# Transformer block with windowed attention, gated convolution branch and squared-ReLU MLP

A Trainium2 kernel in Tile, and a series of changes to it. Each change is traced through the code, then its result is given.

The kernel holds activations transposed, splits the float32 operands of the projection and MLP matmuls into a float32r high and low part, and sums three products in PSUM. After start, the dense work (input projections, output projection, MLP chunks) is written as generators; those up to the first MLP chunk are chained, and SCHED interleaves the chain's steps with the attention units, each traced as attn_a, attn_b and attn_c. The convolutions run on the vector engine at a late priority and leave their sums in "y" tiles, which ln normalises; ln and norm_attn write the "mix" tiles that out reads. Tile pools with fixed slot counts per tag hold all buffers: a tile gets its slot at its first write, in the order the code writes that tag, and gives it back after its last access. Data dependencies between engines are tracked from the traced accesses.

## The inputs

The reference program's inputs, by name, type and shape:

~~~text
x: float32 [1, 1024, 1024]
rel_bias: float32 [32, 8]
norm_mix_g: float32 [1, 1024]
w_in: float32 [1, 1024, 1792]
q_norm_g: float32 [1, 64]
k_norm_g: float32 [1, 64]
sinks: float32 [1, 8]
conv_w: float32 [1, 31, 512]
conv_b: float32 [1, 512]
conv_ln_g: float32 [1, 512]
conv_ln_b: float32 [1, 512]
attn_out_g: float32 [1, 512]
conv_out_g: float32 [1, 512]
w_out: float32 [1, 1024, 1024]
norm_mlp_g: float32 [1, 1024]
w_mlp_up: float32 [1, 1024, 4096]
w_mlp_down: float32 [1, 4096, 1024]
~~~

## The kernel

This version passes the check below.

~~~python
import math
from contextlib import ExitStack
import numpy as np
import concourse.bacc as bacc
import concourse.bass as bass
import concourse.tile as tile
from concourse import mybir
from concourse.bass_utils import run_bass_kernel_spmd
from concourse.masks import make_identity
F32 = mybir.dt.float32
F32R = mybir.dt.float32r
AF = mybir.ActivationFunctionType
ALU = mybir.AluOpType
AX = mybir.AxisListType
P = 128
T = 1024
D = 1024
KC = D // P
HT = 512
NB = T // P
DFF = 4096
NF = DFF // P
TAPS = 31
PAD = TAPS - 1
CC = 512
NCT = CC // P
EPS = 1e-6
NEG = -1e30
FC = 2
POOL_EVERY = 100
BOOST = 1500
LAG_C = 4
N0 = 1
ORDER = "u1,u2,u3,k,q0,v,q1,q2,q3"
SCHED = "16,u,2,u,2,u,1,u,1,L,u,1,u,1,u,u,u,u,u,u,2,u,1,u,1,u,1,u,1,u,1,u,1,u,1,u"
LO0 = "pool"
LO1 = "vector"
PV_NMIX, PV_NMLP, PV_CW, PV_CB, PV_LG, PV_LB, PV_AG, PV_CG, PV_QG, PV_KG, PV_SINK, PV_N = (
    0, 8, 16, 140, 144, 148, 152, 156, 160, 161, 162, 170)
class Builder:
    def __init__(self, ctx, tc, io):
        self.tc = tc
        self.nc = tc.nc
        self.io = io
        e = ctx.enter_context
        self.cp = e(tc.tile_pool(name="cp", bufs=1))
        self.wp = e(tc.tile_pool(name="wp", bufs=3))
        self.ap = e(tc.tile_pool(name="ap", bufs=16))
        self.mp = e(tc.tile_pool(name="mp", bufs=1))
        self.sp = e(tc.tile_pool(name="sp", bufs=2))
        self.ps = e(tc.tile_pool(name="ps", bufs=1, space=bass.MemoryType.PSUM))
        self.dp = e(tc.tile_pool(name="dp", bufs=1, space=bass.MemoryType.DRAM))
        self.uid = 0
        self.y = {}
    def nm(self, s):
        self.uid += 1
        return f"{s}_{self.uid}"
    def psum(self, tag):
        n = {"mm": 3, "sc": 2, "tr": 2, "o": 1}[tag]
        return self.ps.tile([P, 512], F32, tag=tag, name=self.nm(tag), bufs=n)
    def a4(self, dtype, name, shape=(P, 1024)):
        return self.ap.tile(list(shape), dtype, tag="a", name=self.nm(name), bufs=16)
    def tmp(self, name, shape=(P, 1024), dtype=F32):
        return self.mp.tile(list(shape), dtype, tag="t", name=self.nm(name), bufs=8)
    def half(self, name, tag="sq", bufs=3):
        return self.sp.tile([P, HT], F32, tag=tag, name=self.nm(name), bufs=bufs)
    def small(self, name, cols, bufs=4):
        return self.sp.tile([P, cols], F32, tag=f"{name}_{cols}", name=self.nm(name), bufs=bufs)
    def dma(self, out, in_):
        self.nc.sync.dma_start(out, in_)
    def chain(self, gens):
        for g in gens:
            for _ in g:
                yield True
    def run(self, gen):
        for _ in gen:
            self.flush()
    def flush(self):
        while self.bg_step(1):
            pass
    def bg_step(self, n):
        for _ in range(n):
            if not self.bg:
                return False
            with self.tc.high_priority(BOOST):
                if next(self.bg[0], None) is None:
                    self.bg.pop(0)
        return True
    def load_w(self, src):
        raw = self.wp.tile([P, 1024], F32, tag="raw", name=self.nm("raw"), bufs=3)
        self.dma(raw, src)
        return raw
    def split_w(self, raw, eng, down=False):
        nc = self.nc
        if down:
            hi, lo = self.a4(F32R, "dh"), self.a4(F32R, "dl")
            nc.scalar.copy(hi, raw)
            eng.tensor_tensor(lo, raw, hi.bitcast(F32), ALU.subtract)
            return hi, lo
        hi = self.wp.tile([P, 1024], F32R, tag="hi", name=self.nm("whi"), bufs=2)
        lo = self.wp.tile([P, 1024], F32R, tag="lo", name=self.nm("wlo"), bufs=2)
        nc.scalar.copy(hi, raw)
        eng.tensor_tensor(lo, raw, hi.bitcast(F32), ALU.subtract)
        return hi, lo
    def plan_w(self, seq):
        self.wseq = seq
        self.wraw = []
        self.wsp = []
    def load_to(self, k):
        while len(self.wraw) < min(k + 1, len(self.wseq)):
            self.wraw.append(self.load_w(self.wseq[len(self.wraw)][0]))
    def split_to(self, k):
        while len(self.wsp) < min(k + 1, len(self.wseq)):
            i = len(self.wsp)
            self.load_to(i)
            self.wsp.append(self.split_w(self.wraw[i], *self.wseq[i][1:]))
    def next_w(self, ahead=1):
        k = self.wk
        self.wk += 1
        self.split_to(k)
        self.load_to(k + 3)
        self.split_to(k + ahead)
        return self.wsp[k]
    def mm3k(self, ps, w, x, kc, first, last):
        nc = self.nc
        ws = slice(kc * P, (kc + 1) * P)
        xh, xl = x
        nc.tensor.matmul(ps, w[0][:, ws], xh, start=first, stop=False)
        nc.tensor.matmul(ps, w[0][:, ws], xl, start=False, stop=False)
        nc.tensor.matmul(ps, w[1][:, ws], xh, start=False, stop=last)
    def mm3(self, ps, w, xs):
        for kc, x in enumerate(xs):
            self.mm3k(ps, w, x, kc, kc == 0, kc == len(xs) - 1)
    def rsqrt(self, out, in_, scale, cols):
        nc = self.nc
        t = self.small("rs", cols)
        nc.vector.tensor_scalar(t, in_, scale, EPS, ALU.mult, ALU.add)
        nc.gpsimd.tensor_tensor(out, t, self.mhalf[:, :cols], ALU.pow)
    def hs(self, h):
        return slice(h * HT, (h + 1) * HT)
    def build(self):
        nc, io = self.nc, self.io
        cp = self.cp
        self.pv = cp.tile([P, PV_N], F32, tag="pv", name="pv")
        nc.scalar.dma_start(self.pv, io["pv"])
        wi, wo = io["w_in"], io["w_out"]
        pl, ve = nc.gpsimd, nc.vector
        names = ORDER.split(",")
        win = {"k": [12], "v": [13], **{f"q{j}": [8 + j] for j in range(4)}, **{f"u{j}": [2 * j, 2 * j + 1] for j in range(4)}}
        lo0, lo1 = ({"pool": pl, "vector": ve}[n] for n in (LO0, LO1))
        nch = NF // FC
        mlp_order = [(c, (0,)) for c in range(N0)] + [(c, (0, 1)) for c in range(N0, nch)] + [(c, (1,)) for c in range(N0)]
        def mw(c):
            return [e for f in range(c * FC, c * FC + FC) for e in ((io["w_up"][f], pl), (io["w_down"][f], pl, True))]
        self.plan_w([(wi[0], ve), (wi[1], ve)] + [(wi[i], pl) for n in names for i in win[n]]
                    + [(wo[m], lo0) for m in range(8)] + [w for c, _ in mlp_order[:N0] for w in mw(c)]
                    + [(wo[m], lo1) for m in range(8)] + [w for c, _ in mlp_order[N0:] for w in mw(c)])
        self.wk = 0
        self.load_to(0)
        self.xraw = []
        for kc in range(KC):
            raw = self.tmp("xraw")
            self.dma(raw, io["xT"][kc * P:(kc + 1) * P, :])
            self.xraw.append(raw)
        self.load_to(2)
        self.ones = cp.tile([P, P], F32, tag="ones", name="ones")
        nc.vector.memset(self.ones, 1.0)
        self.mhalf = cp.tile([P, 16], F32, tag="mhalf", name="mhalf")
        nc.vector.memset(self.mhalf, -0.5)
        self.bones = cp.tile([P, 2], F32, tag="bones", name="bones")
        nc.vector.memset(self.bones, 0.0)
        nc.vector.memset(self.bones[0:64, 0:1], 1.0)
        nc.vector.memset(self.bones[64:128, 1:2], 1.0)
        self.ident = cp.tile([P, P], F32, tag="ident", name="ident")
        make_identity(nc, self.ident)
        warm = cp.tile([P, 1], F32, tag="warm", name="warm")
        nc.scalar.activation(warm, self.mhalf[:, 0:1], AF.Sigmoid)
        self.start()
        self.mix = {}
        self.bg = []
        self.rq_done = set()
        self.build_bias()
        self.qkv_begin()
        self.X = {}
        self.x1g = {}
        self.sumsq = {}
        self.exp_after = None
        self.last_exp = None
        make = {"k": lambda: self.qkv(4), "v": lambda: self.qkv(5), **{f"q{j}": (lambda j=j: self.qkv(j)) for j in range(4)},
                **{f"u{j}": (lambda j=j: self.ug(j)) for j in range(4)}}
        dense = [make[n]() for n in names]
        dense.append(self.out(0))
        for c, hh in mlp_order[:N0]:
            dense.append(self.chunk(c, hh, False))
        dense = self.chain(dense)
        units = [(j, 2 * h + i) for h in range(2) for j in range(4) for i in range(2)]
        st = {}
        n = len(units)
        i = 0
        for tok in SCHED.split(","):
            if tok == "L":
                self.bg.append(self.ln(0))
            elif tok != "u":
                for _ in range(int(tok)):
                    next(dense, None)
                    self.flush()
                continue
            else:
                with self.tc.high_priority(BOOST):
                    if 0 <= i - 1 < n:
                        self.attn_b(st[i - 1])
                    if 0 <= i - LAG_C < n:
                        self.attn_c(st[i - LAG_C])
                    if i < n:
                        st[i] = self.attn_a(*units[i])
                if i - LAG_C == n // 2 - 1:
                    self.bg.append(self.norm_attn(0))
                i += 1
            self.flush()
        assert i == n + LAG_C
        self.run(dense)
        self.bg.append(self.norm_attn(1))
        self.bg.append(self.ln(1))
        self.flush()
        for _ in self.out(1):
            pass
        k = N0
        for c, hh in mlp_order[N0:]:
            last = [h for h in hh if c == (nch - 1 if h == 0 or N0 == 0 else N0 - 1)]
            for _ in self.chunk(c, hh, True, last):
                pass
    def start(self):
        nc = self.nc
        self.hg = [None] * NCT
        self.split_to(0)
        w0 = self.wsp[0]
        self.xg = []
        pss = [self.psum("mm") for _ in range(2)]
        acc = [None, None]
        for kc in range(KC):
            raw = self.xraw[kc]
            hi, lo = self.a4(F32R, "xh"), self.a4(F32R, "xl")
            g = self.pv[:, PV_NMIX + kc:PV_NMIX + kc + 1]
            nc.scalar.activation(hi, raw, AF.Copy, scale=g)
            nc.vector.scalar_tensor_tensor(lo, raw, g, hi.bitcast(F32), ALU.mult, ALU.subtract)
            self.xg.append((hi, lo))
            for h in range(2):
                self.mm3k(pss[h], w0, (hi[:, self.hs(h)], lo[:, self.hs(h)]), kc, kc == 0, kc == KC - 1)
        self.split_to(1)
        w1 = self.wsp[1]
        self.load_to(3)
        rbc = self.cp.tile([P, 1024], F32, tag="rbc", name="rbc")
        for kc in range(KC):
            raw = self.xraw[kc]
            if kc == 0:
                nc.gpsimd.tensor_tensor(rbc, raw, raw, ALU.mult)
            elif kc < 3:
                nc.gpsimd.tensor_tensor(raw, raw, raw, ALU.mult)
                nc.gpsimd.tensor_tensor(rbc, rbc, raw, ALU.add)
            else:
                nc.scalar.square(raw, raw)
                if kc > 3:
                    nc.vector.tensor_tensor(self.xraw[3], self.xraw[3], raw, ALU.add)
        u, gs = self.hg_tile(0), []
        for h in range(2):
            nc.scalar.copy(u[:, self.hs(h)], pss[h])
        self.r = self.cp.tile([P, NB], F32, tag="r", name="r")
        self.rbc = rbc
        with self.tc.high_priority(BOOST):
            nc.vector.tensor_tensor(rbc, rbc, self.xraw[3], ALU.add)
            ps = self.psum("o")
            for b in range(NB):
                bs = slice(b * P, (b + 1) * P)
                nc.tensor.matmul(ps[:, b:b + 1], rbc[:, bs], self.ones[:, 0:1], start=True, stop=True)
            self.rsqrt(self.r, ps[:, :NB], 1.0 / D, NB)
            for h in range(2):
                nc.scalar.copy(rbc[:, self.hs(h)], self.bcast_ps(self.r[:, 4 * h:4 * h + 4]))
        for h in range(2):
            ps = self.psum("mm")
            self.mm3(ps, w1, self.xsl(h))
            g = self.half("g", "xr", 2)
            gs.append(g)
            nc.scalar.copy(g, ps)
        self.wk = 2
        self.split_to(2)
        with self.tc.high_priority(BOOST):
            self.hglu(0, u, gs, nc.vector)
    def xsl(self, h):
        return [(a[:, self.hs(h)], b[:, self.hs(h)]) for a, b in self.xg]
    def bcast_ps(self, col):
        ps = self.psum("tr")
        for i in range(4):
            self.nc.tensor.matmul(ps[:, i * P:(i + 1) * P], col[:, i:i + 1].broadcast_to([P, P]), self.ident,
                                  start=True, stop=True)
        return ps
    def hg_tile(self, ct):
        hg = self.mp.tile([P, PAD + T], F32, tag="hg", name=self.nm("hg"), bufs=4)
        self.nc.gpsimd.memset(hg[:, 0:PAD], 0.0)
        self.hg[ct] = hg
        return hg[:, PAD:PAD + T]
    def hglu(self, ct, u, gs, eng):
        nc = self.nc
        for h in range(2):
            cs = self.hs(h)
            g = gs[h]
            eng.tensor_tensor(g, g, self.rbc[:, cs], ALU.mult)
            nc.scalar.activation(g, g, AF.Sigmoid)
            eng.tensor_tensor(u[:, cs], u[:, cs], self.rbc[:, cs], ALU.mult)
            eng.tensor_tensor(u[:, cs], u[:, cs], g, ALU.mult)
        for h in range(2):
            self.conv(ct, h)
    def ug(self, ct):
        nc = self.nc
        u, gs = self.hg_tile(ct), []
        for i in range(2):
            w = self.next_w()
            for h in range(2):
                ps = self.psum("mm")
                self.mm3(ps, w, self.xsl(h))
                if i == 0:
                    t = u[:, self.hs(h)]
                else:
                    t = self.half("g", "xr", 2)
                    gs.append(t)
                nc.scalar.copy(t, ps)
                if i == 1 and h == 1:
                    self.hglu(ct, u, gs, nc.gpsimd)
                yield True
    def conv(self, ct, h):
        nc = self.nc
        p0 = self.tc.cur_priority
        self.tc.cur_priority = 100000 + (h * NCT + ct) * 1000
        y = self.mp.tile([P, HT], F32, tag="y", name=self.nm("y"), bufs=8)
        self.y[ct, h] = y
        for k in range(TAPS):
            src = self.hg[ct][:, h * HT + k:h * HT + k + HT]
            w = self.pv[:, PV_CW + ct * TAPS + k:PV_CW + ct * TAPS + k + 1]
            if k == 0:
                nc.vector.tensor_scalar(y, src, w, self.pv[:, PV_CB + ct:PV_CB + ct + 1], ALU.mult, ALU.add)
            else:
                nc.vector.scalar_tensor_tensor(y, src, w, y, ALU.mult, ALU.add)
        self.tc.cur_priority = p0
    def qkv_begin(self):
        nc = self.nc
        self.Q = [self.mp.tile([P, 4, HT], F32, tag="Q", name=self.nm("Q"), bufs=2) for _ in range(2)]
        self.kh = self.mp.tile([P, 1024], F32, tag="f", name="kh", bufs=4)
        self.vraw = self.tmp("vraw")
        self.rq = self.cp.tile([P, 4, NB, 2], F32, tag="rq", name="rq")
        self.rk = self.cp.tile([P, NB, 2], F32, tag="rk", name="rk")
        self.r2 = self.cp.tile([P, NB, 2], F32, tag="r2", name="r2")
        rb = self.r.unsqueeze(2).broadcast_to([P, NB, 2])
        nc.vector.tensor_tensor(self.r2, rb, rb, ALU.mult)
    def qkv(self, j):
        nc = self.nc
        w = self.next_w()
        sqs = []
        for h in range(2):
            cs = self.hs(h)
            ps = self.psum("mm")
            self.mm3(ps, w, self.xsl(h))
            dst = self.Q[h][:, j] if j < 4 else (self.kh[:, cs] if j == 4 else self.vraw[:, cs])
            nc.scalar.copy(dst, ps)
            if j != 5:
                sq = self.half("sq")
                nc.scalar.square(sq, ps)
                sqs.append(sq)
            if h == 1:
                self.bg.append(self.v_tok() if j == 5 else self.qk_stats(j, sqs))
            yield True
    def qk_stats(self, j, sqs):
        nc = self.nc
        st = self.psum("tr")
        for b in range(NB):
            i = b % 4
            nc.tensor.matmul(st[:, 2 * b:2 * b + 2], sqs[b // 4][:, i * P:(i + 1) * P], self.bones, start=True, stop=True)
        stv = st[:, :2 * NB].rearrange("p (b g) -> p b g", g=2)
        t = self.small("qst", 2 * NB, 2)
        tv = t.rearrange("p (b g) -> p b g", g=2)
        nc.vector.tensor_tensor(tv, stv, self.r2, ALU.mult)
        nc.vector.tensor_scalar(t, t, 1.0 / 64, EPS, ALU.mult, ALU.add)
        nc.gpsimd.tensor_tensor(t, t, self.mhalf, ALU.pow)
        yield True
        rb = self.r.unsqueeze(2).broadcast_to([P, NB, 2])
        if j < 4:
            nc.vector.scalar_tensor_tensor(self.rq[:, j], tv, 1.0 / math.sqrt(64.0), rb, ALU.mult, ALU.mult)
            self.rq_done.add(j)
            return
        nc.vector.tensor_tensor(self.rk, tv, rb, ALU.mult)
        for h in range(2):
            ps = self.psum("tr")
            cols = self.half("kc")
            nc.vector.tensor_copy(cols.rearrange("p (b g d) -> p b g d", b=4, g=2),
                                  self.rk[:, 4 * h:4 * h + 4, :].unsqueeze(3).broadcast_to([P, 4, 2, 64]))
            for i in range(4):
                nc.tensor.matmul(ps[:, i * P:(i + 1) * P], cols[:, i * P:(i + 1) * P], self.ident, start=True, stop=True)
            yield True
            cs = self.hs(h)
            nc.vector.scalar_tensor_tensor(self.kh[:, cs], self.kh[:, cs], self.qkg, ps, ALU.mult, ALU.mult)
    def v_tok(self):
        nc = self.nc
        self.v = self.mp.tile([P, NB, P], F32, tag="f", name="v", bufs=4)
        for h in range(2):
            ps = self.psum("tr")
            for i in range(4):
                b = 4 * h + i
                nc.tensor.transpose(ps[:, i * P:(i + 1) * P], self.vraw[:, b * P:(b + 1) * P], self.ident)
            for i in range(4):
                b = 4 * h + i
                nc.scalar.activation(self.v[:, b, :], ps[:, i * P:(i + 1) * P], AF.Copy, scale=self.r[:, b:b + 1])
            yield True
    def build_bias(self):
        nc, io = self.nc, self.io
        self.qkg = self.cp.tile([P, 1], F32, tag="qkg", name="qkg")
        self.nsink = self.cp.tile([P, 4, 2, 2], F32, tag="nsink", name="nsink")
        sk = self.pv[:, PV_SINK:PV_SINK + 8].rearrange("p (g j) -> p j g", g=2)
        for b2 in range(2):
            nc.vector.tensor_scalar(self.nsink[:, :, b2, :], sk, -1.0, None, ALU.mult)
        nc.vector.tensor_tensor(self.qkg, self.pv[:, PV_QG:PV_QG + 1], self.pv[:, PV_KG:PV_KG + 1], ALU.mult)
        rb = self.cp.tile([32, 8], F32, tag="rb", name="rb")
        b1 = self.half("rb")
        oh, e = b1[0:32, 0:128], b1[0:8, 128:512]
        nc.scalar.dma_start(rb, io["rel_bias"])
        nc.scalar.dma_start(oh, io["onehot"])
        ps = self.psum("o")
        nc.tensor.matmul(ps[0:8, 0:P], rb, oh, start=True, stop=True)
        nc.vector.memset(e, NEG)
        nc.vector.tensor_copy(e[:, 128:256], ps[0:8, 0:P])
        scr = self.dp.tile([8, P, 384], F32, name="escr")
        nc.scalar.dma_start(scr, e.unsqueeze(1).broadcast_to([8, P, 384]))
        self.bias = []
        for g in range(2):
            bt = self.mp.tile([P, 4, 256], F32, tag="f", name=self.nm("bias"), bufs=4)
            base = scr[4 * g:4 * g + 4]
            src = bass.AP(base.tensor, base.offset + 127, [[383, P], [P * 384, 4], [1, 256]])
            nc.scalar.dma_start(bt, src)
            self.bias.append(bt)
    def attn_a(self, j, bp):
        nc = self.nc
        u = dict(j=j, bp=bp)
        u["s"] = s = self.tmp("s", (P, 4, 256))
        u["mx"] = mx = self.small("mx", 4)
        for g in range(2):
            gp = slice(64 * g, 64 * g + 64)
            psv = self.psum("sc").rearrange("p (b w) -> p b w", b=2)
            for b2 in range(2):
                b = 2 * bp + b2
                W = P if b == 0 else 2 * P
                k0 = (b + 1) * P - W
                nc.tensor.matmul(psv[:, b2, 256 - W:], self.Q[b // 4][gp, j, b % 4 * P:(b % 4 + 1) * P], self.kh[gp, k0:k0 + W],
                                 start=True, stop=True)
            for b2 in range(2):
                b = 2 * bp + b2
                W = P if b == 0 else 2 * P
                sl = s[:, 2 * b2 + g, 256 - W:]
                nc.scalar.activation(sl, psv[:, b2, 256 - W:], AF.Copy, scale=self.rq[:, j, b, g:g + 1])
                nc.vector.tensor_tensor_reduce(sl, sl, self.bias[g][:, j, 256 - W:], 1.0, NEG,
                                               ALU.add, ALU.max, mx[:, 2 * b2 + g:2 * b2 + g + 1])
        return u
    def attn_b(self, u):
        nc = self.nc
        s, j, bp = u["s"], u["j"], u["bp"]
        ns = self.nsink[:, j].rearrange("p b g -> p (b g)")
        nm, es, den, rd = (self.small(x, 4) for x in ("nm", "es", "den", "rd"))
        nc.vector.scalar_tensor_tensor(nm, u["mx"], -1.0, ns, ALU.mult, ALU.min)
        nc.vector.tensor_tensor(es, nm, ns, ALU.subtract)
        for i in range(4):
            lo = P if bp == 0 and i < 2 else 0
            with ExitStack() as c:
                if self.exp_after is not None:
                    c.enter_context(self.tc.issue_after(self.exp_after))
                nc.scalar.activation(s[:, i, lo:], s[:, i, lo:], AF.Exp, bias=nm[:, i:i + 1], accum_out=den[:, i:i + 1])
        self.last_exp = nc.scalar.activation(es, es, AF.Exp).ins
        nc.vector.tensor_tensor(den, den, es, ALU.add)
        nc.vector.reciprocal(rd, den)
        if bp == 0:
            nc.gpsimd.tensor_tensor(s[:, 0:2, P:], s[:, 0:2, P:], rd[:, 0:2].unsqueeze(2).broadcast_to([P, 2, P]), ALU.mult)
            nc.gpsimd.tensor_tensor(s[:, 2:4, :], s[:, 2:4, :], rd[:, 2:4].unsqueeze(2).broadcast_to([P, 2, 256]), ALU.mult)
        else:
            nc.gpsimd.tensor_tensor(s, s, rd.unsqueeze(2).broadcast_to([P, 4, 256]), ALU.mult)
    def attn_c(self, u):
        nc = self.nc
        s, j, bp = u["s"], u["j"], u["bp"]
        po = self.psum("o")
        pT = self.tmp("pT", (P, 2, HT))
        for c in range(2):
            ps = self.psum("tr")
            i0 = 2 if bp == 0 and c == 0 else 0
            for i in range(i0, 4):
                nc.tensor.transpose(ps[:, i * P:(i + 1) * P], s[:, i, c * P:(c + 1) * P], self.ident)
            nc.scalar.copy(pT[:, c, i0 * P:], ps[:, i0 * P:])
        for b2 in range(2):
            b = 2 * bp + b2
            for g in range(2):
                gp = slice(64 * g, 64 * g + 64)
                i = 2 * b2 + g
                c0 = 1 if b == 0 else 0
                for c in range(c0, 2):
                    nc.tensor.matmul(po[gp, b2 * P:(b2 + 1) * P], self.v[:, b - 1 + c, gp], pT[:, c, i * P:(i + 1) * P],
                                     start=c == c0, stop=c == 1)
        nc.scalar.copy(self.Q[bp // 2][:, j, bp % 2 * 256:(bp % 2 + 1) * 256], po[:, :2 * P])
    def norm_half(self, h, srcs, goff, kc0):
        nc = self.nc
        acc = self.half("nacc")
        for j, s in enumerate(srcs):
            if j == 0:
                nc.scalar.square(acc, s)
            else:
                sq = self.half("sq")
                nc.scalar.square(sq, s)
                nc.vector.tensor_tensor(acc, acc, sq, ALU.add)
        yield True
        ps = self.psum("tr")
        for i in range(4):
            nc.tensor.matmul(ps[:, i:i + 1], acc[:, i * P:(i + 1) * P], self.ones[:, 0:1], start=True, stop=True)
        rc = self.small("rc", 4)
        self.rsqrt(rc, ps[:, 0:4], 1.0 / 512, 4)
        yield True
        rb = self.bcast_ps(rc)
        for j, s in enumerate(srcs):
            nc.vector.scalar_tensor_tensor(s, s, self.pv[:, goff + j:goff + j + 1], rb, ALU.mult, ALU.mult)
            mt = self.a4(F32R, "mix", (P, 2, HT))
            self.mix[kc0 + j, h] = (mt[:, 0, :], mt[:, 1, :])
            nc.scalar.copy(mt[:, 0, :], s)
            nc.gpsimd.tensor_tensor(mt[:, 1, :], s, mt[:, 0, :].bitcast(F32), ALU.subtract)
        yield True
    def norm_attn(self, h):
        return self.norm_half(h, [self.Q[h][:, j] for j in range(4)], PV_AG, 0)
    def ln(self, h):
        nc = self.nc
        zs = []
        for i in range(4):
            if i % 2 == 0:
                zt = self.tmp("z", (P, 2, CC))
            ps = self.psum("mm")
            for ct in range(NCT):
                nc.tensor.transpose(ps[:, ct * P:(ct + 1) * P], self.y[ct, h][:, i * P:(i + 1) * P], self.ident)
            st = self.small("bn", 6)
            nc.vector.bn_stats(st, ps)
            mv = self.small("mv", 2)
            nc.vector.bn_aggr(mv, st)
            rs = self.small("rs1", 1)
            self.rsqrt(rs, mv[:, 1:2], 1.0, 1)
            nc.vector.tensor_scalar(zt[:, i % 2, :], ps, mv[:, 0:1], rs, ALU.subtract, ALU.mult)
            zs.append(zt[:, i % 2, :])
            yield True
        cts = []
        for ct in range(NCT):
            ps = self.psum("mm")
            for i in range(4):
                nc.tensor.transpose(ps[:, i * P:(i + 1) * P], zs[i][:, ct * P:(ct + 1) * P], self.ident)
            c = self.y[ct, h]
            with ExitStack() as es:
                if self.last_exp is not None:
                    es.enter_context(self.tc.issue_after(self.last_exp))
                silu = nc.scalar.activation(c, ps, AF.Silu, scale=self.pv[:, PV_LG + ct:PV_LG + ct + 1],
                                            bias=self.pv[:, PV_LB + ct:PV_LB + ct + 1]).ins
            if ct == NCT - 1:
                self.exp_after = silu
            cts.append(c)
            if ct % 2 == 1:
                yield True
        yield from self.norm_half(h, cts, PV_CG, 4)
    def out(self, h):
        nc = self.nc
        xq = self.mp.tile([P, 4, HT], F32, tag="Q", name=self.nm("Xq"), bufs=2)
        acc = self.rbc[:, self.hs(h)]
        for m in range(KC):
            w = self.next_w()
            xr = self.half("xr", "xr", 2)
            self.dma(xr, self.io["xT"][m * P:(m + 1) * P, self.hs(h)])
            ps = self.psum("mm")
            self.mm3(ps, w, [self.mix[kc, h] for kc in range(KC)])
            X = xq[:, m] if m < 4 else self.mp.tile([P, HT], F32, tag="y", name=self.nm("X"), bufs=8)
            self.X[m, h] = X
            nc.vector.tensor_tensor(X, ps, xr, ALU.add)
            if h == 0:
                xx = self.a4(F32R, "x1g", (P, 2, HT))
            else:
                xx = self.mp.tile([P, 2, HT], F32R, tag="hg" if m < 4 else "f", name=self.nm("x1g"), bufs=4)
            hi, lo = xx[:, 0], xx[:, 1]
            self.x1g[m, h] = (hi, lo)
            g = self.pv[:, PV_NMLP + m:PV_NMLP + m + 1]
            nc.scalar.activation(hi, X, AF.Copy, scale=g)
            nc.vector.scalar_tensor_tensor(lo, X, g, hi.bitcast(F32), ALU.mult, ALU.subtract)
            if m == 0:
                nc.scalar.square(acc, X)
            else:
                sq = self.half("sq")
                nc.scalar.square(sq, X)
                nc.gpsimd.tensor_tensor(acc, acc, sq, ALU.add)
            if m == KC - 1:
                self.sumsq[h] = acc
                self.x1_norm(h)
            yield True
    def x1_norm(self, h):
        nc = self.nc
        acc = self.sumsq[h]
        ps = self.psum("o")
        nc.tensor.matmul(ps, self.ones, acc, start=True, stop=True)
        nc.vector.tensor_scalar(acc, ps, 1.0 / D, EPS, ALU.mult, ALU.add)
        for m in range(KC):
            nc.gpsimd.tensor_tensor(self.X[m, h], self.X[m, h], acc, ALU.mult)
        nc.vector.reciprocal(acc, acc)
    def chunk(self, c, hh, full, last=()):
        nc, io = self.nc, self.io
        wd, at = [], {}
        for f in range(FC):
            w = self.next_w(2 if full else 1)
            wd.append(self.next_w(1))
            for h in hh:
                t = self.tmp("at", (P, 2, HT), F32R)
                at[f, h] = (t[:, 0], t[:, 1])
                ps = self.psum("mm")
                self.mm3(ps, w, [self.x1g[m, h] for m in range(KC)])
                r = self.half("rl")
                nc.scalar.activation(r, ps, AF.Relu)
                a = self.half("a", "xr", 2)
                nc.scalar.square(a, r)
                nc.scalar.copy(t[:, 0], a)
                nc.vector.tensor_tensor(t[:, 1], a, t[:, 0].bitcast(F32), ALU.subtract)
                yield True
        for h in hh:
            cs = self.hs(h)
            for m in range(KC):
                ps = self.psum(("tr", "sc")[m % 2] if full else "mm")
                for f in range(FC):
                    self.mm3k(ps, wd[f], at[f, h], m, f == 0, f == FC - 1)
                X = self.X[m, h]
                nc.vector.tensor_tensor(X, ps, X, ALU.add)
                if h in last:
                    nc.vector.tensor_tensor(X, X, self.rbc[:, cs], ALU.mult)
                    self.dma(io["outT"][m * P:(m + 1) * P, cs], X)
                if m % 4 == 3:
                    yield True
def _bucket(n):
    n = np.asarray(n)
    large = 16 + (np.log(np.maximum(n, 1) / 16) / np.log(128 / 16) * 16).astype(np.int32)
    large = np.minimum(large, 31)
    return np.where(n < 16, n, large).astype(np.int32)
def kernel(x, rel_bias, norm_mix_g, w_in, q_norm_g, k_norm_g, sinks, conv_w, conv_b,
           conv_ln_g, conv_ln_b, attn_out_g, conv_out_g, w_out, norm_mlp_g, w_mlp_up, w_mlp_down):
    a = np.asarray
    x = a(x)
    xT = np.ascontiguousarray(x[0].T)
    def tiles(w, n):
        return np.ascontiguousarray(w.reshape(KC, P, n, P).transpose(2, 1, 0, 3).reshape(n, P, KC * P))
    pair = np.concatenate([np.concatenate([np.arange(j * 64, j * 64 + 64), np.arange((4 + j) * 64, (4 + j) * 64 + 64)])
                           for j in range(4)])
    cols = []
    for ct in range(4):
        cols += [768 + ct * P + np.arange(P), 1280 + ct * P + np.arange(P)]
    cols = np.concatenate(cols + [pair, 512 + np.arange(256)])
    w_in_t = tiles(a(w_in)[0][:, cols], 14)
    w_out0 = a(w_out)[0]
    w_out_t = tiles(np.concatenate([w_out0[:512][pair], w_out0[512:]]), 8)
    w_up_t = tiles(a(w_mlp_up)[0], NF)
    w_dn_t = np.ascontiguousarray(a(w_mlp_down)[0].reshape(NF, P, D))
    def col(v):
        return a(v)[0].reshape(-1, P).T
    cw = a(conv_w)[0].T.reshape(4, P, TAPS).transpose(1, 0, 2).reshape(P, 4 * TAPS)
    pv = np.ascontiguousarray(np.concatenate([
        col(norm_mix_g), col(norm_mlp_g), cw, col(conv_b), col(conv_ln_g), col(conv_ln_b),
        a(attn_out_g)[0][pair].reshape(4, P).T, col(conv_out_g),
        np.concatenate([a(q_norm_g)[0]] * 2)[:, None], np.concatenate([a(k_norm_g)[0]] * 2)[:, None],
        np.broadcast_to(a(sinks)[0], (P, 8))], axis=1))
    onehot = np.zeros((32, P), np.float32)
    onehot[_bucket(127 - np.arange(P)), np.arange(P)] = 1.0
    ins = {"xT": xT, "w_in": w_in_t, "w_out": w_out_t, "w_up": w_up_t, "w_down": w_dn_t, "pv": pv,
           "rel_bias": np.ascontiguousarray(a(rel_bias)), "onehot": onehot}
    nc = bacc.Bacc("TRN2", target_bir_lowering=False, num_devices=1)
    io = {n: nc.dram_tensor(n, v.shape, mybir.dt.from_np(v.dtype), kind="ExternalInput").ap() for n, v in ins.items()}
    io["outT"] = nc.dram_tensor("outT", (D, T), F32, kind="ExternalOutput").ap()
    with tile.TileContext(nc, schedule_with_timeline_sim=True) as tc, ExitStack() as ctx:
        bld = Builder(ctx, tc, io)
        bld.build()
    nc.compile()
    r = run_bass_kernel_spmd(nc, [ins], core_ids=[0])
    return np.ascontiguousarray(r.results[0]["outT"].T)[None]
~~~

## The check

Each version is built for the chip and then run in the instruction-level simulator with its race detector on. The run must end, and the outputs must be finite and agree with the reference within bounds. A version can fail by a data race (a PSUM bank conflict among them), a semaphore race, a deadlock, NaN or inf, wrong values, a read of memory that it has not written, or a refusal by the build. The simulator fills memory that was never written with NaN and refuses most reads of bytes that still belong to an earlier tile. Tile gives a tile its slot at its first write; tiles of one tag take their slots in the order in which the code first writes them, while other ready work may be reordered; a deadlock over slots is found when the kernel is built.

## Change 1, to the kernel above

~~~diff
--- before.py
+++ after.py
@@ -29,10 +29,13 @@
 FC = 2
 POOL_EVERY = 100
 BOOST = 1500
+LAG_B = 1
 LAG_C = 4
+UNITS = "00,01,10,11,20,21,30,31,02,03,12,13,22,23,32,33"
 N0 = 1
 ORDER = "u1,u2,u3,k,q0,v,q1,q2,q3"
-SCHED = "16,u,2,u,2,u,1,u,1,L,u,1,u,1,u,u,u,u,u,u,2,u,1,u,1,u,1,u,1,u,1,u,1,u,1,u"
+SCHED = "16d u 2d u 2d u d u d u d u d u u u u u L0 u N0 2d u d u d u d u d u d u d u d u 2d N1 L1"
+LANES = "00,20,01,21;10,30,11,31"
 LO0 = "pool"
 LO1 = "vector"
 PV_NMIX, PV_NMLP, PV_CW, PV_CB, PV_LG, PV_LB, PV_AG, PV_CG, PV_QG, PV_KG, PV_SINK, PV_N = (
@@ -52,6 +55,7 @@
         self.dp = e(tc.tile_pool(name="dp", bufs=1, space=bass.MemoryType.DRAM))
         self.uid = 0
         self.y = {}
+        self.conv_last = {}
     def nm(self, s):
         self.uid += 1
         return f"{s}_{self.uid}"
@@ -197,38 +201,26 @@
         st = {}
         n = len(units)
         i = 0
-        for tok in SCHED.split(","):
-            if tok == "L":
-                self.bg.append(self.ln(0))
-            elif tok != "u":
-                for _ in range(int(tok)):
-                    next(dense, None)
+        for tok in SCHED.split():
+            if tok[0] in "LN":
+                self.bg.append((self.ln if tok[0] == "L" else self.norm_attn)(int(tok[1])))
+                self.flush()
+            elif tok[-1] == "d":
+                for _ in range(int(tok[:-1] or 1)):
+                    next(dense)
                     self.flush()
-                continue
             else:
                 with self.tc.high_priority(BOOST):
-                    if 0 <= i - 1 < n:
-                        self.attn_b(st[i - 1])
+                    if 0 <= i - LAG_B < n:
+                        self.attn_b(st[i - LAG_B])
                     if 0 <= i - LAG_C < n:
                         self.attn_c(st[i - LAG_C])
                     if i < n:
                         st[i] = self.attn_a(*units[i])
-                if i - LAG_C == n // 2 - 1:
-                    self.bg.append(self.norm_attn(0))
                 i += 1
-            self.flush()
-        assert i == n + LAG_C
-        self.run(dense)
-        self.bg.append(self.norm_attn(1))
-        self.bg.append(self.ln(1))
-        self.flush()
-        for _ in self.out(1):
+        assert i >= n + LAG_C
+        for _ in dense:
             pass
-        k = N0
-        for c, hh in mlp_order[N0:]:
-            last = [h for h in hh if c == (nch - 1 if h == 0 or N0 == 0 else N0 - 1)]
-            for _ in self.chunk(c, hh, True, last):
-                pass
     def start(self):
         nc = self.nc
         self.hg = [None] * NCT
@@ -307,8 +299,13 @@
             nc.scalar.activation(g, g, AF.Sigmoid)
             eng.tensor_tensor(u[:, cs], u[:, cs], self.rbc[:, cs], ALU.mult)
             eng.tensor_tensor(u[:, cs], u[:, cs], g, ALU.mult)
-        for h in range(2):
-            self.conv(ct, h)
+        self.ready = getattr(self, "ready", set()) | {f"{ct}0", f"{ct}1"}
+        for lane in LANES.split(";"):
+            for name in lane.split(","):
+                if name not in self.ready:
+                    break
+                if name not in self.conv_last:
+                    self.conv(int(name[0]), int(name[1]))
     def ug(self, ct):
         nc = self.nc
         u, gs = self.hg_tile(ct), []
@@ -328,17 +325,24 @@
                 yield True
     def conv(self, ct, h):
         nc = self.nc
+        name = f"{ct}{h}"
+        lane = next(ln.split(",") for ln in LANES.split(";") if name in ln)
+        i = lane.index(name)
         p0 = self.tc.cur_priority
-        self.tc.cur_priority = 100000 + (h * NCT + ct) * 1000
+        self.tc.cur_priority = 100000 + i * 1000
         y = self.mp.tile([P, HT], F32, tag="y", name=self.nm("y"), bufs=8)
         self.y[ct, h] = y
         for k in range(TAPS):
             src = self.hg[ct][:, h * HT + k:h * HT + k + HT]
             w = self.pv[:, PV_CW + ct * TAPS + k:PV_CW + ct * TAPS + k + 1]
             if k == 0:
-                nc.vector.tensor_scalar(y, src, w, self.pv[:, PV_CB + ct:PV_CB + ct + 1], ALU.mult, ALU.add)
+                with ExitStack() as es:
+                    if i:
+                        es.enter_context(self.tc.issue_after(self.conv_last[lane[i - 1]]))
+                    nc.vector.tensor_scalar(y, src, w, self.pv[:, PV_CB + ct:PV_CB + ct + 1], ALU.mult, ALU.add)
             else:
-                nc.vector.scalar_tensor_tensor(y, src, w, y, ALU.mult, ALU.add)
+                op = nc.vector.scalar_tensor_tensor(y, src, w, y, ALU.mult, ALU.add)
+        self.conv_last[name] = op.ins
         self.tc.cur_priority = p0
     def qkv_begin(self):
         nc = self.nc
~~~

The change rewrites SCHED with d, u, L and N tokens, adds LAG_B, UNITS and conv lanes ordered by issue_after, and replaces the code after the schedule with one loop that drains dense. Two things are to be checked: whether the generators chained in dense store every tile of outT, and whether the lane edges agree with the order in which the "y" tiles are first written.

The list handed to `dense = self.chain(dense)` holds nine projection generators, `self.out(0)` and, since `N0 = 1`, the single call `self.chunk(c, hh, False)` with c = 0 and hh = (0,). Three ug generators yield 4 times each, six qkv generators twice each, out(0) 8 times and the chunk 2 + 2 times: 36 steps. SCHED takes 24 + 11 = 35 of them through `next(dense)`, and `for _ in dense:` takes the last. The store to outT stands under `if h in last:`, and this chunk call keeps the default `last=()`, so the test is false. The diff deletes the loops that ran `self.out(1)` and the chunks of `mlp_order[N0:]`, so the 36 steps store no tile of outT.

The convolutions first write their "y" tiles as 00, 10, 20, 01, 21, 30, 11, 31: eight tiles for 8 slots. Each issue_after edge leads from an earlier name in that list to a later one, so the lanes agree with it. The output keeps its NaN fill in all 1024 × 1024 elements.

Verdict: it produces NaN or inf.

Result: the version produced NaN or inf.

~~~text
output 0 (1, 1024, 1024): relative error nan (under 2e-2 is asked for); farthest at (0, 0, 0): nan for 47.34086608886719; 1048576 of 1048576 elements are not finite
~~~

## Change 2, to the kernel above

~~~diff
--- before.py
+++ after.py
@@ -33,6 +33,7 @@
 N0 = 1
 ORDER = "u1,u2,u3,k,q0,v,q1,q2,q3"
 SCHED = "16,u,2,u,2,u,1,u,1,L,u,1,u,1,u,u,u,u,u,u,2,u,1,u,1,u,1,u,1,u,1,u,1,u,1,u"
+LANES = "00,20,01,21;10,30,11,31"
 LO0 = "pool"
 LO1 = "vector"
 PV_NMIX, PV_NMLP, PV_CW, PV_CB, PV_LG, PV_LB, PV_AG, PV_CG, PV_QG, PV_KG, PV_SINK, PV_N = (
@@ -52,6 +53,7 @@
         self.dp = e(tc.tile_pool(name="dp", bufs=1, space=bass.MemoryType.DRAM))
         self.uid = 0
         self.y = {}
+        self.conv_last = {}
     def nm(self, s):
         self.uid += 1
         return f"{s}_{self.uid}"
@@ -307,8 +309,13 @@
             nc.scalar.activation(g, g, AF.Sigmoid)
             eng.tensor_tensor(u[:, cs], u[:, cs], self.rbc[:, cs], ALU.mult)
             eng.tensor_tensor(u[:, cs], u[:, cs], g, ALU.mult)
-        for h in range(2):
-            self.conv(ct, h)
+        self.ready = getattr(self, "ready", set()) | {f"{ct}0", f"{ct}1"}
+        for lane in LANES.split(";"):
+            for name in lane.split(","):
+                if name not in self.ready:
+                    break
+                if name not in self.conv_last:
+                    self.conv(int(name[0]), int(name[1]))
     def ug(self, ct):
         nc = self.nc
         u, gs = self.hg_tile(ct), []
@@ -328,17 +335,24 @@
                 yield True
     def conv(self, ct, h):
         nc = self.nc
+        name = f"{ct}{h}"
+        lane = next(ln.split(",") for ln in LANES.split(";") if name in ln)
+        i = lane.index(name)
         p0 = self.tc.cur_priority
-        self.tc.cur_priority = 100000 + (h * NCT + ct) * 1000
+        self.tc.cur_priority = 100000 + i * 1000
         y = self.mp.tile([P, HT], F32, tag="y", name=self.nm("y"), bufs=8)
         self.y[ct, h] = y
         for k in range(TAPS):
             src = self.hg[ct][:, h * HT + k:h * HT + k + HT]
             w = self.pv[:, PV_CW + ct * TAPS + k:PV_CW + ct * TAPS + k + 1]
             if k == 0:
-                nc.vector.tensor_scalar(y, src, w, self.pv[:, PV_CB + ct:PV_CB + ct + 1], ALU.mult, ALU.add)
+                with ExitStack() as es:
+                    if i:
+                        es.enter_context(self.tc.issue_after(self.conv_last[lane[i - 1]]))
+                    nc.vector.tensor_scalar(y, src, w, self.pv[:, PV_CB + ct:PV_CB + ct + 1], ALU.mult, ALU.add)
             else:
-                nc.vector.scalar_tensor_tensor(y, src, w, y, ALU.mult, ALU.add)
+                op = nc.vector.scalar_tensor_tensor(y, src, w, y, ALU.mult, ALU.add)
+        self.conv_last[name] = op.ins
         self.tc.cur_priority = p0
     def qkv_begin(self):
         nc = self.nc
~~~

The change has hglu trace the convolutions in the two sequences of LANES as their inputs become ready, each starting after its lane predecessor through issue_after. Two things are to be checked: whether the issue_after edges and the first-write order of the "y" tiles can be satisfied together, and whether all eight self.y entries are traced before ln reads them.

hglu runs for ct = 0 in start, then for 1, 2 and 3 in u1, u2 and u3. Walking each lane up to the first name outside `self.ready` traces 00; then 10; then 20, 01, 21; then 30, 11, 31. Names already in `self.conv_last` are skipped, so the convolutions write eight "y" tiles for `bufs=8` and none of them waits for another's release; the X tiles that out later writes under this tag wait for ln, as before. The edges are 00→20→01→21 and 10→30→11→31. Each leads from an instruction traced earlier to one traced later, and so does the first-write order, so together they form no cycle. Lane neighbours write different y tiles, so no data rests on an edge that only orders the vector queue.

The last hglu is traced at i == 1 and h == 1 of u3, which is dense step 12, inside the first token, 16. ln(0) is appended after 16 + 2 + 2 + 1 + 1 = 22 steps, and ln(1) after `self.run(dense)`. Both find all eight keys of self.y, each with its 31 taps traced.

Verdict: it passes the check.

Result: the version passed the check.

## Change 3, on top of change 2

~~~diff
--- before.py
+++ after.py
@@ -29,10 +29,12 @@
 FC = 2
 POOL_EVERY = 100
 BOOST = 1500
+LAG_B = 1
 LAG_C = 4
+UNITS = "00,01,10,11,20,21,30,31,02,03,12,13,22,23,32,33"
 N0 = 1
 ORDER = "u1,u2,u3,k,q0,v,q1,q2,q3"
-SCHED = "16,u,2,u,2,u,1,u,1,L,u,1,u,1,u,u,u,u,u,u,2,u,1,u,1,u,1,u,1,u,1,u,1,u,1,u"
+SCHED = "16d u 2d u 2d u d u d u d u d u u u u u L0 u N0 2d u d u d u d u d u d u d u d u 2d N1 L1"
 LANES = "00,20,01,21;10,30,11,31"
 LO0 = "pool"
 LO1 = "vector"
@@ -194,43 +196,35 @@
         dense.append(self.out(0))
         for c, hh in mlp_order[:N0]:
             dense.append(self.chunk(c, hh, False))
+        dense.append(self.out(1))
+        for c, hh in mlp_order[N0:]:
+            last = [h for h in hh if c == (nch - 1 if h == 0 or N0 == 0 else N0 - 1)]
+            dense.append(self.chunk(c, hh, True, last))
         dense = self.chain(dense)
-        units = [(j, 2 * h + i) for h in range(2) for j in range(4) for i in range(2)]
+        units = [(int(a[0]), int(a[1])) for a in UNITS.split(",")]
         st = {}
         n = len(units)
         i = 0
-        for tok in SCHED.split(","):
-            if tok == "L":
-                self.bg.append(self.ln(0))
-            elif tok != "u":
-                for _ in range(int(tok)):
-                    next(dense, None)
+        for tok in SCHED.split():
+            if tok[0] in "LN":
+                self.bg.append((self.ln if tok[0] == "L" else self.norm_attn)(int(tok[1])))
+                self.flush()
+            elif tok[-1] == "d":
+                for _ in range(int(tok[:-1] or 1)):
+                    next(dense)
                     self.flush()
-                continue
             else:
                 with self.tc.high_priority(BOOST):
-                    if 0 <= i - 1 < n:
-                        self.attn_b(st[i - 1])
+                    if 0 <= i - LAG_B < n:
+                        self.attn_b(st[i - LAG_B])
                     if 0 <= i - LAG_C < n:
                         self.attn_c(st[i - LAG_C])
                     if i < n:
                         st[i] = self.attn_a(*units[i])
-                if i - LAG_C == n // 2 - 1:
-                    self.bg.append(self.norm_attn(0))
                 i += 1
-            self.flush()
-        assert i == n + LAG_C
-        self.run(dense)
-        self.bg.append(self.norm_attn(1))
-        self.bg.append(self.ln(1))
-        self.flush()
-        for _ in self.out(1):
+        assert i >= n + LAG_C
+        for _ in dense:
             pass
-        k = N0
-        for c, hh in mlp_order[N0:]:
-            last = [h for h in hh if c == (nch - 1 if h == 0 or N0 == 0 else N0 - 1)]
-            for _ in self.chunk(c, hh, True, last):
-                pass
     def start(self):
         nc = self.nc
         self.hg = [None] * NCT
~~~

The change moves out(1) and the remaining chunks into dense, takes units from UNITS, and places both ln and norm_attn calls by SCHED tokens, the half-1 pair before the first chunk ends. Two things are to be checked: whether the "a" slots for half-1 mix tiles come free without any later-written "a" tile, and whether rq, v and self.mix are traced before their readers.

Tag "a" has 16 slots. Once out(0) has read the eight half-0 mix tiles, eight slots hold x1g of half 0 and eight are free. Dense steps 33 and 34, the two f steps of chunk 0, write both dh and dl pairs, taking four. SCHED reaches N1 and L1 after 24 + 11 = 35 steps: N1's four mix tiles fill the free slots, and L1's four wait for the dh and dl tiles, last read by m = 4..7 in step 36. That step writes no "a" tile. Its "mm" tiles follow ln(1)'s eight, which the z and Silu reads empty without an "a" slot, and its operands come from steps 33 and 34. It runs, and four slots come free.

Each `d` flushes bg, so rq[:, 0] to rq[:, 3] are traced after steps 16, 20, 22 and 24, before units 0, 2, 4 and 6. v is traced by step 18, before attn_c begins at i = 4. N0 follows i = 11, where attn_c of unit 7 writes the last of Q[0], and N1 follows i = 19, attn_c of unit 15. L0 and N0 precede step 25, the first of out(0); N1 and L1 precede step 37, the first of out(1).

Verdict: it passes the check.

Result: the version passed the check.

## Change 4, on top of change 2

~~~diff
--- before.py
+++ after.py
@@ -346,13 +346,9 @@
             src = self.hg[ct][:, h * HT + k:h * HT + k + HT]
             w = self.pv[:, PV_CW + ct * TAPS + k:PV_CW + ct * TAPS + k + 1]
             if k == 0:
-                with ExitStack() as es:
-                    if i:
-                        es.enter_context(self.tc.issue_after(self.conv_last[lane[i - 1]]))
-                    nc.vector.tensor_scalar(y, src, w, self.pv[:, PV_CB + ct:PV_CB + ct + 1], ALU.mult, ALU.add)
+                nc.vector.tensor_scalar(y, src, w, self.pv[:, PV_CB + ct:PV_CB + ct + 1], ALU.mult, ALU.add)
             else:
-                op = nc.vector.scalar_tensor_tensor(y, src, w, y, ALU.mult, ALU.add)
-        self.conv_last[name] = op.ins
+                nc.vector.scalar_tensor_tensor(y, src, w, y, ALU.mult, ALU.add)
         self.tc.cur_priority = p0
     def qkv_begin(self):
         nc = self.nc
~~~

The change removes the issue_after edge between lane neighbours in conv, together with the assignment to self.conv_last, while hglu keeps its test of that dictionary. Two things are to be checked: whether every "y" tile that the calls from hglu allocate can get one of the 8 slots, and whether self.y[ct, h] holds the complete 31-tap sum when ln reads it.

`self.conv_last` now stays empty, so hglu's test `if name not in self.conv_last:` is true for every ready name in front of a break. The four hglu calls therefore trace 1 (00), 2 (00, 10), 5 (00, 20, 01, 21, 10) and 8 convolutions: 16 "y" tiles. The first eight fill the 8 slots. Each of them is replaced in self.y by a later call, so its only accessors are its own 31 vector instructions, which besides the tile itself read hg and pv alone. Each slot comes back when those finish, and the second eight take them. Nothing in this chain waits on ln or out.

The ct = 3 call traces all eight names, so every `self.y[ct, h] = y` ends on a tile of that call. Its k = 0 tap writes the tile whole and 30 more taps accumulate in it, a dependency tracked on y itself. hg[ct] is unchanged since the products in hglu, so a repeated convolution gives the same sum. That call is dense step 12 and ln(0) follows step 22, so ln reads complete sums.

Verdict: it passes the check.

Result: the version passed the check.

## Change 5, on top of change 3

~~~diff
--- before.py
+++ after.py
@@ -340,13 +340,9 @@
             src = self.hg[ct][:, h * HT + k:h * HT + k + HT]
             w = self.pv[:, PV_CW + ct * TAPS + k:PV_CW + ct * TAPS + k + 1]
             if k == 0:
-                with ExitStack() as es:
-                    if i:
-                        es.enter_context(self.tc.issue_after(self.conv_last[lane[i - 1]]))
-                    nc.vector.tensor_scalar(y, src, w, self.pv[:, PV_CB + ct:PV_CB + ct + 1], ALU.mult, ALU.add)
+                nc.vector.tensor_scalar(y, src, w, self.pv[:, PV_CB + ct:PV_CB + ct + 1], ALU.mult, ALU.add)
             else:
-                op = nc.vector.scalar_tensor_tensor(y, src, w, y, ALU.mult, ALU.add)
-        self.conv_last[name] = op.ins
+                nc.vector.scalar_tensor_tensor(y, src, w, y, ALU.mult, ALU.add)
         self.tc.cur_priority = p0
     def qkv_begin(self):
         nc = self.nc
~~~

The change drops the issue_after edge and the recording of self.conv_last from conv, under the token schedule that places L0 and L1 explicitly. Two things are to be checked: whether the self.y entries that ln reads are complete convolutions of their own ct and h, and whether all "y" tiles, from conv and later from out, can obtain slots in their first-write order.

With `self.conv_last` left empty, each hglu call traces every ready name in front of a break again: 1, 2, 5 and 8 convolutions for ct = 0 to 3. The ct = 3 call, dense step 12, covers all eight names, so self.y holds its tiles when L0 comes after step 24 and L1 after step 35. Each tile is written whole at k = 0 and receives 30 accumulating taps from `self.hg[ct]`, which stays as hglu's products left it. The index pair comes from the name itself, so ct and h match the key.

The tag sees 8 + 8 convolution tiles, then four X tiles per half from out, over 8 slots. The first eight are touched only by their own taps and free themselves for the second eight. X of half 0 waits for L0's norm_half, whose mix tiles use slots of xg, last read in step 24. X of half 1 waits for L1's norm_half; its mix tiles get slots when step 36 finishes with chunk 0's dh and dl. Step 36 is traced before out(1) and first-writes no tile of either tag, so every tile obtains a slot.

Verdict: it passes the check.

Result: the version passed the check.

## Change 6, on top of change 3

~~~diff
--- before.py
+++ after.py
@@ -34,7 +34,7 @@
 UNITS = "00,01,10,11,20,21,30,31,02,03,12,13,22,23,32,33"
 N0 = 1
 ORDER = "u1,u2,u3,k,q0,v,q1,q2,q3"
-SCHED = "16d u 2d u 2d u d u d u d u d u u u u u L0 u N0 2d u d u d u d u d u d u d u d u 2d N1 L1"
+SCHED = "16d u 2d u 2d u d u d u d u d u u u u u L0 u N0 2d u d u d u d u d u d u d u d u N1 L1"
 LANES = "00,20,01,21;10,30,11,31"
 LO0 = "pool"
 LO1 = "vector"
~~~

The change deletes the last 2d token of SCHED, so N1 and L1 are traced two dense steps earlier, inside the first chunk. Two things are to be checked: whether the "a" slots needed by the half-1 mix tiles come free without the dh and dl tiles written after them, and whether the closing loop over dense runs every step left over.

SCHED now runs 24 + 9 = 33 dense steps before N1 and L1. Step 33 is the f = 0 step of chunk 0, so only the first dh and dl are written; `self.split_to(k + ahead)` writes the second pair in step 34, behind the eight half-1 mix tiles in tag "a". Of 16 slots, 8 hold x1g of half 0, read until the last chunk of that half, and 2 hold the first dh and dl. Six remain: four for N1, two for L1.

The seventh mix tile then waits for dh or dl, which `self.mm3k(ps, wd[f], at[f, h], m, f == 0, f == FC - 1)` reads for every m. The products of m = 0, 1, 2 hold the 3 "mm" slots open for f = 1, so m = 3 gets none. f = 1 needs the second dh and dl, which stand behind the seventh mix tile. The circle is closed.

The loop `for _ in dense:` does take steps 34 to 36, out(1) and the remaining chunks, so every step is traced. The build finds no slot to release.

Verdict: it deadlocks.

Result: the version deadlocked.

~~~text
DeadlockException: Deadlock detected!
Tile whi_546_3151 (needed by I-3153, InstTensorCopy from kernel.py::106) is waiting for a slot of tag 'hi' of pool 'wp' (bufs=2); all of that tag's slots are held by whi_524_3010, whi_540_3113.
Tile raw_545_3149 (needed by I-3150, InstDMACopy from kernel.py::74) is waiting for a slot of tag 'raw' of pool 'wp' (bufs=3); all of that tag's slots are held by raw_456_2771, raw_523_3008, raw_539_3111.
Tile mm_533_3070 (needed by I-3071, InstMatmult from kernel.py::132) is waiting for a slot of tag 'mm' of pool 'ps' (bufs=3); all of that tag's slots are held by mm_530_3046, mm_531_3054, mm_532_3062.
[cut]
~~~
